# A change to a kernel

A Trainium2 kernel in raw Bass. Each change is traced through the code before it is run; then its result is given, and at the end why.

## The inputs

From the reference program:

~~~python
D_MODEL = 1024
BATCH = 1
SEQ = 256
DEPTH = 2
GRID_W = 64
CTX_LEN = 256
Q_BLOCK = 128
ROPE_BASE = 10000.0
EPS = 1e-6
MLA_HEADS = 8
MLA_NOPE = 64
MLA_ROPE = 32
MLA_QK = MLA_NOPE + MLA_ROPE
MLA_V = 64
MLA_Q_RANK = 384
MLA_KV_RANK = 256
GQA_HEADS = 8
GQA_KV_HEADS = 2
GQA_GROUP = GQA_HEADS // GQA_KV_HEADS
GQA_DIM = 64
FOUR_GROUPS = 4
FOUR_GROUP_DIM = 128
FOUR_WIDTH = FOUR_GROUPS * FOUR_GROUP_DIM
D_FF = 2816
CONV_W = 3
N_BRANCH = 3
KV_COLS = MLA_KV_RANK + MLA_ROPE + 2 * GQA_KV_HEADS * GQA_DIM
Q_COLS = MLA_Q_RANK + GQA_HEADS * GQA_DIM
FOUR_START = KV_COLS + Q_COLS
GATE_START = FOUR_START + FOUR_WIDTH
IN_COLS = GATE_START + N_BRANCH * D_MODEL
A_HEADS = 8
A_HEAD_DIM = 64
A_WIDTH = A_HEADS * A_HEAD_DIM
DILATED_PATTERNS = ((128, 1), (512, 4), (2048, 16))
A_HALF_STEPS = 64
A_BLOCK = 64
REL_BUCKETS = 32
REL_MAX_DISTANCE = 1024
B_HEADS = 4
B_KEY_DIM = 128
B_VAL_DIM = 256
B_K_WIDTH = B_HEADS * B_KEY_DIM
B_V_WIDTH = B_HEADS * B_VAL_DIM
CHUNK = 32
def setup_inputs(seed=0):
    out = dict(first_inputs(seed))
    for name, value in second_inputs(seed + 1).items():
        if name != "x":
            out[name + "_2"] = value
    return out
def setup_inputs(seed=0):
    import zlib
    import numpy as np
    out = dict(_drawn_inputs(seed))
    spreads = {}
    factors = {'ctx': 2.968,
     'b_mod': 3.808,
     'g_norm1': 8.0,
     'g_norm2': 6.056,
     'g_cq': 8.0,
     'g_ckv': 8.0,
     'g_qn_mla': 8.0,
     'g_kn_mla': 8.0,
     'g_qn_gqa': 8.0,
     'g_kn_gqa': 8.0,
     'conv_b': 8.0,
     'gla_gate_up_2': 2.674,
     'gla_gate_bias_2': 7.741,
     'gla_norm_2': 28.764,
     'hgrn_lower_bounds_2': 8.0,
     'hgrn_norm_2': 25.542,
     'rel_bias_2': 8.0}
    for name, (base, spread) in spreads.items():
        noise = np.random.default_rng([zlib.crc32(name.encode()), seed]).standard_normal(out[name].shape)
        drawn = base * np.exp(spread * noise) if base else spread * noise
        out[name] = __import__('jax').numpy.asarray(drawn.astype(out[name].dtype))
    for name, factor in factors.items():
        out[name] = (out[name] * factor).astype(out[name].dtype)
    return out
~~~

## The kernel

This version passes the check below. Parts that the changes do not touch are left out, as marked.

~~~python
from contextlib import ExitStack
import concourse.bass as bass
import numpy as np
from concourse import mybir
F32 = mybir.dt.float32
F32R = mybir.dt.float32r
U32 = mybir.dt.uint32
ALU = mybir.AluOpType
ACT = mybir.ActivationFunctionType
AX = mybir.AxisListType
P = 128
D = 1024
# ... lines 13 to 17 left out
HEADS = 8
NOPE, ROPE, MLA_QK, MLA_V = 64, 32, 96, 64
Q_RANK, KV_RANK = 384, 256
GQA_KV, GQA_DIM = 2, 64
AT_CKV, AT_KROPE, AT_KG, AT_VG = 0, 256, 288, 416
AT_CQ, AT_QG, AT_FOUR, AT_GATE = 544, 928, 1440, 1952
# ... lines 24 to 29 left out
KF = D_FF // P
# ... lines 31 to 76 left out
class Units:
    def __init__(self):
        self.turn, self.made, self.reads = 0, 0, [0] * GEMM_BANKS
# ... lines 80 to 85 left out
    def event(self):
        self.made += 1
        return self.made_now()
    def made_now(self):
        return self.made if self.loop is None else self.loop[0] * self.loop[1] + self.made
# ... lines 91 to 93 left out
    def enter(self, i, banks, events):
# ... lines 95 to 97 left out
        self.loop = (i, events, per, self.made, list(self.reads))
    def leave(self, times):
        _, events, per, made, reads = self.loop
        assert self.made - made == events and [a - b for a, b in zip(self.reads, reads)] == per
        self.made = made + times * events
        self.reads = [r + times * p for r, p in zip(reads, per)]
        self.loop = None
class Tally:
    def __init__(self, sem):
        self.sem, self.n, self.loop = sem, 0, None
    def next(self, by=1):
        self.n += by
        return self.now()
# ... lines 111 to 119 left out
class Ring:
    def __init__(self, sems):
        self.n, self.landed = 0, [Tally(s) for s in sems]
    def next(self, loads=1):
        s = self.n % RING
        self.n += 1
        return s, self.landed[s].next(16 * loads)
# ... lines 127 to 137 left out
GQA_HEADS_OF = {"k": GQA_KV, "q": HEADS}
# ... lines 139 to 148 left out
def two_block_kernel(nc, a, out):
    ctx = ExitStack()
    with ctx:
# ... lines 152 to 292 left out
        scores_done, max_done, exp_done = sem("scores_done"), sem("max_done"), sem("exp_done")
        pT_done, pT_copied, biased = sem("pT_done"), sem("pT_copied"), sem("biased")
# ... lines 295 to 315 left out
        def _(pe):
# ... lines 317 to 319 left out
            seen = {s: Tally(s) for s in (xn_ready, h_ready, h_even, sums_ready, nrm_ready, gqa_ready, exp_done, pT_copied, biased, m_done,
                                          qe_ready, kd_ready, qd_ready, span2_ready, span3_ready, o_sq, y_ready)}
            sent = {s: Tally(s) for s in (scores_done, pT_done)}
            def weights(loads=1):
                s, v = ring.next(loads)
                pe.wait_ge(landed[s], v)
                return raw_w[:, s, :]
            def release():
                slot_release.append(("mm", u.made))
            def split_weights(k, n, loads=1):
                ring.next(loads)
                p = fine.n % PAIRS
                pe.wait_ge(fine_ready, fine.next())
# ... lines 333 to 346 left out
            def seen_next(s, by=1):
                pe.wait_ge(s, seen[s].next(by))
# ... lines 349 to 360 left out
            def transposes(ins, parts_in=P, width=P):
                ps = begin()
                for j, blk in enumerate(ins):
                    w = blk.shape[1]
                    mm = nc.tensor.transpose(ps[0:w, j * width:j * width + parts_in], blk, ident[0:parts_in, 0:parts_in])
                end(mm)
# ... lines 367 to 458 left out
            def project(l):
# ... lines 460 to 464 left out
                projected.append(u.made)
# ... lines 466 to 469 left out
                        at, d = GAIN_AT[kind, which], GQA_DIM if which else MLA_QK
                        mm = nc.tensor.transpose(ps[0:d, j * P:(j + 1) * P], g_rows[:, l, at:at + d], ident[:, :])
                    end(mm)
            def latents(l):
                for t in range(4):
                    seen_next(xn_ready)
                    transposes([lat_n[:, t % 2, k * P:(k + 1) * P] for k in range(2)])
                    if t < items_of(l):
                        transposes([lat_n[:, t % 2, k * P:(k + 1) * P] for k in range(2, 5)])
                latents_turned.append(u.made)
                if l == 0:
                    gain_transposes()
            def mla_transposes(kind, t, src, copied):
                if kind == "k" or t < ROPED_TILES:
                    seen_next(nrm_ready)
                else:
                    for b, n in copied:
                        pe.wait_ge(bank_read[b], n)
                for h0 in range(0, HEADS, 4):
                    transposes([src[:, h * MLA_QK:(h + 1) * MLA_QK] for h in range(h0, h0 + 4)])
            def gqa_transposes(kind, t):
                seen_next(gqa_ready)
                transposes([turned_gqa_in[:, j * P:(j + 1) * P] for j in range(GQA_HEADS_OF[kind] // GQA_KV)])
            def heads_prep(l):
                tiles = prep_tiles(l)
                def products(kind, t):
                    if (kind, t) == ("q", 0):
                        pe.wait_ge(uq_loaded, 16 * (l + 1))
                    copied = []
                    for half in range(2):
                        if kind == "k":
                            latent_product(latkv, t, w_ukv_sb, 2, 512, 512 * half)
                        else:
                            latent_product(latq, t, w_uq_sb, 3, 384, 384 * half)
                        b = (u.turn - 1) % GEMM_BANKS
                        copied.append((b, u.reads[b]))
                    return copied
                evacuated()
                pe.wait_ge(ukv_loaded, 16 * (l + 1))
                following = products(*tiles[0])
                for s, (kind, t) in enumerate(tiles):
                    copied = following
                    if s + 1 < len(tiles):
                        following = products(*tiles[s + 1])
                    if l == 0:
                        mod_chunk()
                    mla_transposes(kind, t, raw[s % 2], copied)
                    gqa_transposes(kind, t)
            def attend(l):
                evacuated()
                pe.wait_ge(zeros_ready, GQA_KV * (4 + 2 * l))
                def keys_of(i):
                    return (0, 4) if i < 32 else (2, 2)
                def score(i):
                    t, br, h = i // 16, i // 8 % 2, i % 8
                    d, kh = (P, HEADS) if br else (MLA_QK, h)
                    k0, nk = keys_of(i)
                    return (qT[t][0:d, br, h, :], kT[0:d, kh, k0 * P:(k0 + nk) * P])
                def value(i, kt):
                    br, h = i // 8 % 2, i % 8
# ... lines 530 to 539 stand in the diff
                            pe.wait_ge(scores_read, base + i - 1)
                        q, k = score(i)
                        nc.tensor.matmul(pb[4 + J % 2][:, 0:keys_of(i)[1] * P], q, k, start=True, stop=True).then_inc(scores_done, 1)
                    if 2 <= i < heads + 2:
                        J = sent[pT_done].next()
                        pe.wait_ge(exp_done, J)
                        if J > 2:
                            pe.wait_ge(pT_copied, J - 2)
                        for kt in range(keys_of(i - 2)[1]):
                            mm = nc.tensor.transpose(pb[6 + J % 2][:, kt * P:(kt + 1) * P],
# ... lines 550 to 568 stand in the diff
                evacuated(reads)
                ps = begin()
                for l in range(DEPTH):
                    for use, sec in enumerate((2, 5)):
                        blk = mod_t[:, l, sec * KD:(sec + 1) * KD, :].rearrange("p k s -> p (k s)")
                        j = 2 * l + use
                        mm = nc.tensor.transpose(ps[0:2 * KD, j * P:(j + 1) * P], blk, ident[:, :])
                end(mm)
            def fourier(l, among):
                pe.wait_ge(dft_loaded, 16 * (l + 1))
                times = items_of(l) // 2 * FOUR_GROUPS
                copied = []
                for j in range(times + 1):
                    if j < times:
                        s, g = divmod(j, FOUR_GROUPS)
                        ps = begin()
                        b = (u.turn - 1) % GEMM_BANKS
                        for i in range(2):
                            mm = nc.tensor.matmul(ps[:, 0:2 * WAVES], proj[:, 2 * s + i, AT_FOUR + g * P:AT_FOUR + (g + 1) * P],
                                                  dft_l[:, i, :], start=(i == 0), stop=(i == 1))
                        end(mm)
                        copied.append((b, u.reads[b]))
                    if j >= 1:
                        b, n = copied[j - 1]
                        pe.wait_ge(bank_read[b], n)
                        ps = begin()
                        for i in range(2):
                            at = slice(i * WAVES, (i + 1) * WAVES)
                            mm = nc.tensor.matmul(ps[:, at], dft_d[:, i, :], pr[:, (j - 1) % 2, at], start=True, stop=True,
                                                  skip_group_check=True)
                        end(mm)
                    if among and j == 2:
                        among()
            def merge(l):
                turned = list(u.reads)
                n = items_of(l) * P
                def gate(pieces):
                    ps = begin()
                    for k, (w, r) in enumerate(pieces):
                        mm = three(ps[:, 0:n], [v[:, r, :] for v in w], [v[:, k, 0:n] for v in hT], k == 0, k == KD - 1)
                        if r == MERGE_ROWS - 1:
                            end(mm)
                    end(mm)
                with pe.Fori(0, KD // 2) as i:
                    enter_loop(i, 12, 14, [3, 4, 3, 4], True)
                    for _ in range(2):
                        first = split_weights(MERGE_ROWS, P, 3)
                        for b in range(2):
                            gate([(first, 8 * b + k) for k in range(KD)])
                        second = split_weights(MERGE_ROWS, P, 4)
                        gate([(first, 16), (first, 17)] + [(second, k) for k in range(6)])
                        evacuated(turned)
                        pe.wait_ge(o_ready, 8 * l + 2 * items_of(l))
                        for b in range(3):
                            ps = begin()
                            for k in range(4):
                                o, acts = ps[:, 0:n], [v[:, k, 0:n] for v in foT]
                                if b < 2:
                                    o = o.rearrange("p (t c) -> p t c", c=P)
# ... lines 628 to 666 left out
            def ffn_down(l):
                nt = items_of(l)
                made = seen[m_done].n
                parts_n = len(DOWN_ROWS)
                with pe.Fori(0, D // WIDE) as i:
                    enter_loop(i, nt, parts_n - 1 + nt, [1] * parts_n, True)
                    k0, accs = 0, []
                    for part, rows in enumerate(DOWN_ROWS):
                        w = split_weights(rows, WIDE)
                        pe.wait_ge(m_done, made + k0 + rows)
                        for t in range(nt):
                            if part == 0:
                                accs.append(begin())
                            mm = token_rows(accs[t][:, :], mT_parts, k0, t, w, rows, WIDE, part == 0, part == parts_n - 1)
# ... lines 681 to 684 left out
                        k0 += rows
                    leave_loop(D // WIDE)
                seen[m_done].next(KF)
# ... lines 688 to 735 left out
            def scan_scores(d):
# ... lines 737 to 747 left out
                for j, (h, t) in enumerate(tiles):
                    c = h * SEQ + t * P
                    for pair in range(2):
                        sk, tq = [CHUNK * (2 * pair + side) for side in (older, newer)]
# ... lines 752 to 762 left out
                for h in range(GROUP):
                    sk, tq = [h * SEQ + P * side for side in (older, newer)]
# ... lines 765 to 767 left out
            def scan_out(V, v, banks, scored):
                evacuated(scored)
                units = GROUP * V // P
                for un in range(units):
                    h, vh = divmod(un, V // P)
# ... lines 773 to 800 left out
            def out_last(rest):
                part = OUT_PARTS - 1
                for t in range(2):
                    for half, accs in enumerate((held, rest)):
                        if t == 0 and half == 0:
                            w = [split_weights(WIDE_ROWS, WIDE)]
                        elif t == 0:
                            ring.next()
                            pe.wait_ge(fine_ready, fine.next())
# ... lines 810 to 815 left out
            for _ in range(4):
                features()
                second_begun.append(u.made)
# ... lines 819 to 832 left out
            heads_loop(2 * HEADS,
                       lambda i: (qaT[(i % 2) * 64:(i % 2) * 64 + 64, i % HEADS // 2, i // HEADS * P:(i // HEADS + 1) * P],
                                  kaT[(i % 2) * 64:(i % 2) * 64 + 64, i % HEADS // 2, :]),
                       lambda i, kt: va[:, kt, i % HEADS * 64:i % HEADS * 64 + 64], pr2, prT2, lambda i: (0, 2), biased,
# ... lines 837 to 891 left out
        def _(act):
# ... lines 893 to 896 left out
            seen = {s: Tally(s) for s in (x_done, h_ready, h_even, raw_ready, ssh_ready, max_done, pT_done, mid_ready, lng_ready,
                                          f_ready, d_ready, scan_read, ln_root, y_ready)}
            sent = {s: Tally(s) for s in (exp_done, pT_copied)}
# ... lines 900 to 913 left out
            def step(ins):
                ins.then_inc(act_done, 1)
                done.next()
# ... lines 917 to 922 left out
            def seen_next(s, by=1):
                act.wait_ge(s, seen[s].next(by))
# ... lines 925 to 927 left out
            def split(size, loads=1, ahead=0):
                s, v = ring.next(loads)
# ... lines 930 to 933 left out
                coarse.next()
            def split_last(scanned):
                s, v = ring.next()
# ... lines 937 to 939 left out
                coarse.next()
# ... lines 941 to 945 left out
            def mod_chunk(last=False):
                if mod_chunks[0]:
                    skip()
                if not last:
                    ring.next()
# ... lines 951 to 965 left out
            def norm(l, second, nt, updates):
# ... lines 967 to 971 left out
                before = seen[h_ready].n
# ... lines 973 to 1005 left out
                if second:
                    seen[h_even].next()
                    seen[h_ready].next()
                else:
                    seen[h_ready].next(nt)
# ... lines 1011 to 1067 left out
            def heads_prep(l):
# ... lines 1069 to 1091 left out
                    nc.scalar.activation(squared[0], raw[s % 2], ACT.Square).then_inc(sq_ready, 1)
                    at, n = (AT_KG, GQA_KV * GQA_DIM) if kind == "k" else (AT_QG, HEADS * GQA_DIM)
                    nc.scalar.activation(squared[1][:, 0:n], proj[:, t, at:at + n], ACT.Square).then_inc(sq_ready, 1)
                def roots_of(kind):
                    seen_next(ssh_ready)
                    for which in range(2):
                        heads, d = (GQA_HEADS_OF[kind], GQA_DIM) if which else (HEADS, MLA_QK)
                        scale, e = (1.0 / d, 0) if kind == "k" else (1.0, 1 + which)
                        m = nc.scalar.activation(small[:, 16 + 8 * which:16 + 8 * which + heads],
                                                 small[:, 8 * which:8 * which + heads],
                                                 ACT.Sqrt, scale=scale, bias=eps[:, e:e + 1])
                        if which:
                            m.then_inc(rsh_ready, 1)
                        else:
                            step(m)
                def turned_mla(kind, t):
                    gain = 2 * int(kind == "k") + int(t < ROPED_TILES)
                    for h0 in range(0, HEADS, 4):
                        dst = kT[:, h0:h0 + 4, t * P:(t + 1) * P] if kind == "k" else qT[t][:, 0, h0:h0 + 4, :]
                        b, ps = take()
                        read(nc.scalar.activation(dst[0:MLA_QK], ps[0:MLA_QK, :].rearrange("p (h t) -> p h t", h=4), ACT.Identity,
                                                  scale=gain_cols[0:MLA_QK, l, gain:gain + 1]), b)
                def turned_gqa(kind, t):
                    def copy(dst, src, rows_of):
                        if t < ROPED_TILES:
                            return nc.scalar.copy(dst, src)
                        gain = 4 + int(kind == "k")
                        return nc.scalar.activation(dst, src, ACT.Identity, scale=gain_cols[rows_of, l, gain:gain + 1])
                    b, ps = take()
                    if kind == "k":
                        read(copy(kT[:, HEADS, t * P:(t + 1) * P], ps[:, 0:P], slice(0, P)), b)
                    else:
                        per = HEADS // GQA_KV
                        for g in range(GQA_KV):
                            rows_of = slice(g * GQA_DIM, (g + 1) * GQA_DIM)
                            m = copy(qT[t][rows_of, 1, g * per:(g + 1) * per, :],
                                     ps[rows_of, :].rearrange("p (h t) -> p h t", h=per), rows_of)
                            if g < GQA_KV - 1:
                                step(m)
                        read(m, b)
                raw_of(0)
                squares_of(0)
                for s, (kind, t) in enumerate(tiles):
                    roots_of(kind)
                    if s + 1 < len(tiles):
                        raw_of(s + 1)
                        squares_of(s + 1)
                    if l == 0:
                        mod_chunk()
                    turned_mla(kind, t)
                    turned_gqa(kind, t)
            def attend(l):
                p = coarse.n % PAIRS
                o_rows.append(view(SPLIT + (2 * PAIRS - 1 - p) * SLOT, 2, 512))
                def after(g, b, n):
                    act.wait_ge(bank_read[b], n)
                    t, half = divmod(g, 2)
                    nc.scalar.copy(oT[0][:, t, 4 * half:4 * half + 4, :],
                                   o_rows[l][:, half, :].rearrange("p (k n) -> p k n", k=4)).then_inc(o_coarse, 1)
# ... lines 1151 to 1158 stand in the diff
                        seen_next(max_done)
                        if i >= 2:
                            act.wait_ge(pT_done, J - 2)
                        src = pb[4 + J % 2][:, 0:nk] if s_in is None else s_in[:, J % 2, 0:nk]
                        at = 88 if scaled else 48
                        nc.scalar.activation(p_sb[:, J % 2, 0:nk], src, ACT.Exp, bias=small[:, at + J % 4:at + 1 + J % 4],
                                             scale=q_scale[:, i // 16, i % 16:i % 16 + 1] if scaled else 1.0,
                                             accum_out=small[:, 16 + i % 16:17 + i % 16]).then_inc(exp_done, 1)
                    if 2 <= i < heads + 2:
                        nk = keys_of(i - 2)
                        J = sent[pT_copied].next()
                        act.wait_ge(pT_done, J)
# ... lines 1171 to 1187 stand in the diff
                for j in range(times + 1):
                    if j < times:
                        b, ps = take()
                        read(nc.scalar.copy(pr[:, j % 2, 0:2 * WAVES], ps[:, 0:2 * WAVES]), b)
                    if j == 1:
                        split(SLOT, 3)
                    if j >= 1:
                        b, ps = take()
                        if j >= 3:
                            b0, n0 = turned[j - 3]
                            act.wait_ge(bank_read[b0], n0)
                        turned.append((b, u.reads_now(b)))
                        nc.scalar.copy(odd_waves[:, (j - 1) % 2, :], ps[:, WAVES:2 * WAVES]).then_inc(odd_ready, 1)
                    if among and j == 2:
                        among()
            def merge(l):
                n = items_of(l) * P
                act.wait_ge(gates_saved, 16)
                with act.Fori(0, KD // 2) as i:
                    u.enter(i, 12, 14)
                    ring.enter(i, [4, 3, 4, 3])
                    coarse.enter(i, 4)
                    for f in range(2):
                        split(SLOT, 4)
                        for br in range(3):
                            if br == 2:
                                u.event()
                                split(SLOT, 3)
                            b, ps = take()
                            b1 = (u.turn - 4) % GEMM_BANKS
                            act.wait_ge(bank_read[b1], u.reads_now(b1))
                            read(nc.scalar.activation(sg[:, br, 0:n], ps[:, 0:n], ACT.Sigmoid), b)
                        skip(3)
                    for c in (u, ring, coarse):
                        c.leave(KD // 2)
            def mix_out(l):
                for c in range(D // WIDE):
                    split(CHUNK8)
                    u.event()
                    split(CHUNK8)
                    skip(items_of(l))
            def ffn_up(l):
                ns = items_of(l) // 2
                n = items_of(l) * P
                def middle(acc, j, c):
                    b, ps = take()
                    nc.scalar.activation(acc[:, j, 0:n], ps[:, 0:n], ACT.Identity,
                                         scale=cols[:, 2 * l, bass.ds(c + T_TAP1, 1)],
                                         bias=cols[:, 2 * l + 1, bass.ds(c + T_CONVB, 1)]).then_inc(conv_mid, 1)
                    return b, u.reads_now(b)
                def pair(f, used):
                    split(CHUNK8)
                    act.wait_ge(mid_ready, used)
                    taps = [middle(conv_a, j, f + j) for j in range(2)]
                    split(CHUNK8)
                    for j, (b, v) in enumerate(taps):
                        act.wait_ge(bank_read[b], v)
                        nc.scalar.activation(conv_a[:, j, 0:n], conv_a[:, j, 0:n], ACT.Silu).then_inc(silu_done, 1)
                    for j in range(2):
                        middle(conv_v, j, f + j + KF)
                times = D_FF // COLS // 2
                m0 = seen[mid_ready].n
# ... lines 1250 to 1258 left out
                seen[mid_ready].next(KF)
# ... lines 1260 to 1273 left out
            seen[mid_ready].next()
# ... lines 1275 to 1284 left out
            [ring.next() for _ in range(RING)]
# ... lines 1286 to 1290 left out
            for l in range(DEPTH):
# ... lines 1292 to 1307 left out
                seen[y_ready].next(KD)
# ... lines 1309 to 1343 left out
            def scan_norm(banks, scale, bufs=norm_bufs[0]):
                osb, osq, _ = bufs
                seen_next(scan_read)
                if bufs is norm_bufs[0]:
                    act.wait_ge(y_ready, seen[y_ready].n)
# ... lines 1349 to 1355 left out
            def scan_root(V, bufs=norm_bufs[0]):
                b, ps = take()
                read(nc.scalar.activation(bufs[2], ps[:, :], ACT.Sqrt, scale=1.0 / V, bias=eps[:, 3:4]), b)
                seen[y_ready].next()
# ... lines 1360 to 1363 left out
            def out_tail(following):
                split(CHUNK8)
                scanned = u.made
# ... lines 1367 to 1421 left out
            seen[y_ready].next(2)
# ... lines 1423 to 1449 left out
            def values(g):
                return c_in[g % 2][:, C_V, :].rearrange("p (t n) -> p t n", t=2)
# ... lines 1452 to 1456 left out
            tokens_out(values(0))
# ... lines 1458 to 1465 left out
            for g in range(C_GROUPS):
# ... lines 1467 to 1484 left out
                if more:
                    tokens_out(values(g + 1))
# ... lines 1487 to 1496 left out
        def _(dve):
# ... lines 1498 to 1501 left out
            seen = {s: Tally(s) for s in (roots_ready, sq_ready, rsh_ready, scores_done, exp_done, silu_done, conv_mid,
                                          h_coarse, h_even, odd_ready, act_coarse, abs_ready, kd_ready, qd_ready)}
            n_x, n_max, n_bias = [0], [0], [0]
# ... lines 1505 to 1514 left out
            def step(ins):
                ins.then_inc(dve_done, 1)
                done.next()
# ... lines 1518 to 1526 left out
            def seen_next(s, by=1):
                dve.wait_ge(s, seen[s].next(by))
# ... lines 1529 to 1532 left out
            def fine_elsewhere(size):
                pool_fines.append((slots[0] % RING, coarse.n % PAIRS, size, coarse.n + 1))
                slots[0] += 1
                given[0] = coarse.next()
            def fine(size):
# ... lines 1538 to 1542 left out
                dve.wait_ge(coarse_ready, coarse.next())
                nc.vector.tensor_tensor(w_fi[:, p, 0:size], raw_w[:, s, 0:size], w_co[:, p, 0:size].bitcast(F32),
                                        ALU.subtract).then_inc(fine_ready, 1)
            def fine_of(acts, k0, k, t0, t):
                b, ps = take()
                seen_next(act_coarse)
                read(nc.vector.tensor_tensor(acts[1][:, k0:k0 + k, t0:t0 + t],
                                             ps[:, 0:k * t].rearrange("p (k t) -> p k t", k=k),
                                             acts[0][:, k0:k0 + k, t0:t0 + t].bitcast(F32), ALU.subtract), b)
# ... lines 1552 to 1557 left out
            def made(unit):
                dve.wait_ge(gemm_done, unit[1])
                return unit[0], pb[unit[0]]
            def mod_out(unit, l, c, n):
                b, ps = made(unit)
# ... lines 1563 to 1573 left out
            def mod_chunk(units=None, last=False):
                units = units or mod_units(last)
                if filled[0] > FIRST_MOD:
                    mod_out(units[0], *divmod(filled[0] - 1, MOD_CHUNKS), 1)
                if not last:
                    slots[0] += 1
                    filled[0] += 1
                    b, ps = made(units[-1])
# ... lines 1582 to 1600 left out
            def norm(l, second, nt, first=None, started=0):
                used = []
                if second:
# ... lines 1604 to 1615 left out
                    seen[h_even].next()
# ... lines 1617 to 1628 left out
            def norm_out(l, t, second, used, unit=None):
# ... lines 1630 to 1632 left out
                b, ps = made(unit)
# ... lines 1634 to 1649 left out
                if second and t % 2 == 0:
                    nc.vector.tensor_copy(hT[0][:, 4:8, at], affine[:, t % 2, 4:8, :]).then_inc(h_half, 1)
                    seen[h_coarse].next()
# ... lines 1653 to 1693 left out
            def latents(l):
                full = items_of(l)
                used = []
                def turned(t):
# ... lines 1698 to 1706 left out
                    used.append(u.made)
                for t in range(4):
# ... lines 1709 to 1711 left out
                    if t >= 1:
                        turned(t - 1)
                turned(3)
                if l == 0:
                    skip(DEPTH)
            def heads_prep(l):
                tiles = prep_tiles(l)
                def sums_of(kind):
                    for which in range(2):
                        heads, d = (GQA_HEADS_OF[kind], GQA_DIM) if which else (HEADS, MLA_QK)
                        seen_next(sq_ready)
                        m = nc.vector.tensor_reduce(small[:, 8 * which:8 * which + heads],
                                                    squared[which][:, 0:heads * d].rearrange("p (h d) -> p h d", h=heads),
# ... lines 1725 to 1729 left out
                def rotate(dst, src, table, heads, half):
                    ra, rb = [rope_p[:, j].rearrange("p (h f e) -> p h f e", h=heads, f=2) for j in range(2)]
                    for part, factor in ((ra, 0), (rb, 1)):
                        by = table[:, factor:factor + 1, :].rearrange("p o (f e) -> p o f e", f=2).to_broadcast([P, heads, 2, half])
# ... lines 1734 to 1741 left out
                def rotate_gqa(s):
                    kind, t = tiles[s]
                    heads, at = (GQA_KV, AT_KG) if kind == "k" else (HEADS, AT_QG)
                    src = proj[:, t, at:at + heads * GQA_DIM].rearrange("p (h f e) -> p h f e", h=heads, f=2)
                    out = turned_gqa_in[:, 0:heads * GQA_DIM]
                    half = GQA_DIM // 2
                    table = rope_gqa[:, int(kind == "k"), 2 * t:2 * t + 2, :]
                    ra, rb = [rope_t[:, j, 0:heads * GQA_DIM].rearrange("p (h f e) -> p h f e", h=heads, f=2) for j in range(2)]
                    for part, factor in ((ra, 0), (rb, 1)):
                        by = table[:, factor:factor + 1, :].rearrange("p o (f e) -> p o f e", f=2).to_broadcast([P, heads, 2, half])
                        step(nc.vector.tensor_tensor(part, src, by, ALU.mult))
                    settle()
                    ov = out.rearrange("p (a g f e) -> p f g a e", g=GQA_KV, f=2, e=half)
                    av, bv = [v.rearrange("p (g a) f e -> p f g a e", g=GQA_KV) for v in (ra, rb)]
                    step(nc.vector.tensor_tensor(ov[:, 0], av[:, 0], bv[:, 1], ALU.subtract))
                    return nc.vector.tensor_tensor(ov[:, 1], av[:, 1], bv[:, 0], ALU.add)
                def over_heads(v, heads, d):
                    return v.rearrange("p (h o) -> p h o", o=1).to_broadcast([P, heads, d])
                before = None
                skip(2)
                if l == 0:
                    dve.wait_ge(gains_ready, 1)
                dve.wait_ge(tables_ready, 4 * (l + 1))
                for s, (kind, t) in enumerate(tiles):
                    roped = t < ROPED_TILES
                    sums_of(kind)
                    if s + 1 < len(tiles):
                        skip(2)
                    chunk = mod_units() if l == 0 else None
                    skip(2)
                    turning = later()
                    if roped:
                        m = rotate_mla(s)
                        if kind == "k":
                            step(m)
                        else:
                            m.then_inc(nrm_ready, 1)
                    if before:
                        dve.wait_ge(gemm_done, before[1])
                    if roped:
                        m = rotate_gqa(s)
                        if kind == "k":
                            step(m)
                        else:
                            m.then_inc(gqa_ready, 1)
                    elif kind == "q":
                        src = proj[:, t, AT_QG:AT_QG + HEADS * GQA_DIM]
                        nc.vector.tensor_copy(turned_gqa_in.rearrange("p (a g d) -> p g a d", g=GQA_KV, d=GQA_DIM),
                                              src.rearrange("p (g a d) -> p g a d", g=GQA_KV, d=GQA_DIM)).then_inc(gqa_ready, 1)
                    seen_next(rsh_ready)
                    if kind == "q":
                        step(nc.vector.reciprocal(q_scale[:, t, :], small[:, 16:32]))
                    else:
                        link(nc.vector.reciprocal(small[:, 64:74], small[:, 16:26]))
                        heads = raw[s % 2].rearrange("p (h d) -> p h d", h=HEADS)
                        nc.vector.tensor_tensor(heads, heads, over_heads(small[:, 64:72], HEADS, MLA_QK), ALU.mult).then_inc(nrm_ready, 1)
                        keys = turned_gqa_in[:, 0:GQA_KV * GQA_DIM].rearrange("p (h d) -> p h d", h=GQA_KV)
                        src = keys if roped else proj[:, t, AT_KG:AT_KG + GQA_KV * GQA_DIM].rearrange("p (h d) -> p h d", h=GQA_KV)
                        nc.vector.tensor_tensor(keys, src, over_heads(small[:, 72:74], GQA_KV, GQA_DIM), ALU.mult).then_inc(gqa_ready, 1)
                    if chunk:
                        mod_chunk(chunk)
                    before = turning
                settle()
            def attend(l):
                def after(g, b, ps):
                    if g >= 2:
                        dve.wait_ge(o_ready, 8 * l + g - 1)
                    read(nc.vector.tensor_tensor(o_rows[l][:, g % 2, :], o_raw[:, g % 2].rearrange("p k n -> p (k n)"), ps[:, :],
                                                 ALU.mult), b)
# ... lines 1811 to 1818 stand in the diff
                        dve.wait_ge(scores_done, J)
                        src = pb[4 + J % 2][:, 0:keys_of(i)]
                        if bias is not None:
                            if i >= 2:
                                dve.wait_ge(exp_done, J - 2)
                            nc.vector.scalar_tensor_tensor(out=s_sb[:, J % 2, :], in0=src, scalar=A_DIM ** -0.5, in1=bias(i),
                                                           op0=ALU.mult, op1=ALU.add).then_inc(biased, 1)
                            n_bias[0] += 1
                            dve.wait_ge(biased, n_bias[0])
                            src = s_sb[:, J % 2, :]
                        largest = nc.vector.tensor_reduce(small[:, 48 + J % 4:49 + J % 4], src, AX.X, ALU.max, negate=True)
                        if scaled:
                            link(largest)
# ... lines 1832 to 1846 stand in the diff
                        if k == 3:
                            b, ps = take()
                            for b0, n in copied[-4:]:
                                dve.wait_ge(bank_read[b0], n)
                            after(g, b, ps)
                    if i in fills:
                        fill()
            def fourier(l, among):
                times = items_of(l) // 2 * FOUR_GROUPS
                for j in range(times + 1):
                    if j < times:
                        skip()
                    if j >= 1:
                        s, g = divmod(j - 1, FOUR_GROUPS)
                        b, ps = take()
                        y = waves[:, (j - 1) % 2, :]
                        even, odd = ps[:, 0:WAVES], odd_waves[:, (j - 1) % 2, :]
                        seen_next(odd_ready)
                        step(nc.vector.tensor_tensor(y[:, 0:WAVES], even, odd, ALU.add))
                        link(nc.vector.tensor_tensor(y[:, WAVES:SEQ], even[:, WAVES - 2:0:-1], odd[:, WAVES - 2:0:-1], ALU.subtract))
                        read(split_here([v[:, g, s * SEQ:(s + 1) * SEQ] for v in foT], y), b)
                    if j == 2:
                        fine(SLOT)
                    if among and j == 2:
                        among()
            def merge(l):
                n = items_of(l) * P
                dve.wait_ge(o_ready, 8 * l + 2 * items_of(l))
                with dve.Fori(0, KD // 2) as i:
                    u.enter(i, 12, 14)
                    done.enter(i, 6)
                    coarse.enter(i, 4)
                    for f in range(2):
                        fine(SLOT)
                        sigmoids = []
                        for br in range(3):
                            b = u.bank()
                            u.event()
                            sigmoids.append((b, u.reads_now(b)))
                        u.event()
                        fine(SLOT)
                        y = y_sum[:, f, 0:n]
                        for br in range(3):
                            b, ps = take()
                            dve.wait_ge(bank_read[sigmoids[br][0]], sigmoids[br][1])
                            dst = tmp[:, br - 1, 0:n] if br else y
                            read(nc.vector.tensor_tensor(dst, sg[:, br, 0:n], ps[:, 0:n], ALU.mult), b)
                            dve.wait_ge(bank_read[b], u.reads_now(b))
                            if br:
                                link(nc.vector.tensor_tensor(y, y, dst, ALU.add))
                        split_here([v[:, bass.ds(i * 2 + f, 1), 0:n] for v in yT],
                                   y.rearrange("p (o t) -> p o t", o=1)).then_inc(y_ready, 1)
                    for c in (u, done, coarse):
                        c.leave(KD // 2)
                slots[0] += 4 * (KD // 2 - 1)
            def add_to_x(use, t, c, s, b, ps, k):
                gates, pieces = gate_b[use], piece[use]
                read(nc.vector.tensor_tensor(pieces[:, k % 2, :], ps[:, 0:WIDE], gates[:, s, bass.ds(c, WIDE)], ALU.mult), b)
                dve.wait_ge(bank_read[b], u.reads_now(b))
# ... lines 1906 to 1925 left out
            def ffn_up(l):
# ... lines 1927 to 1953 left out
                with dve.Fori(0, times) as i:
                    counts = (u, done, coarse, seen[conv_mid], seen[silu_done])
# ... lines 1956 to 1958 left out
                    seen[conv_mid].enter(i, 8)
                    seen[silu_done].enter(i, 4)
# ... lines 1961 to 2101 left out
            def scan_scores(d):
# ... lines 2103 to 2108 left out
                made(later())
# ... lines 2110 to 2142 left out
            def out_tail(l, norm, rest, following):
# ... lines 2144 to 2150 left out
                dve.wait_ge(coarse_ready, coarse.next())
# ... lines 2152 to 2237 left out
            for scan in range(4):
                grp, d = divmod(scan, 2)
# ... lines 2240 to 2321 left out
        def _(pool):
# ... lines 2323 to 2354 left out
            def weight_fine():
                s, p, size, n = next(given)
# ... lines 2357 to 2369 left out
            def even_fine(l):
                before, made = 4 + 8 * l, 2 * l
                for j in range(items_of(l) // 2):
# ... lines 2373 to 2375 left out
                    pool.wait_ge(h_half, made + j + 1)
# ... lines 2377 to 2379 left out
            heads = 0
            for l in range(DEPTH):
# ... lines 2382 to 2406 left out
                pool.wait_ge(scores_done, heads + 1)
                pool.dma_start(dft_l, a["c_dft_l"].rearrange("(t p) n -> p t n", p=P)).then_inc(dft_loaded, 16)
                for g in range(2 * items_of(l)):
                    t, half = divmod(g, 2)
                    at = slice(4 * half, 4 * half + 4)
                    pool.wait_ge(o_coarse, 8 * l + g + 1)
                    if half == 0:
                        pool.wait_ge(scores_done, heads + 16 * t + 12)
                    nc.gpsimd.tensor_tensor(oT[1][:, t, at, :], o_rows[l][:, half, :].rearrange("p (k n) -> p k n", k=4),
                                            oT[0][:, t, at, :].bitcast(F32), ALU.subtract).then_inc(o_ready, 1)
                heads += 16 * items_of(l)
# ... lines 2418 to 2433 left out
                made = KF * l
# ... lines 2435 to 2441 left out
                pool.wait_ge(mid_ready, made + 2)
                coarse(0)
                with pool.Fori(0, KF - 1) as i:
                    pool.wait_ge(mid_coarse, i + (made + 1))
                    pool.wait_ge(mid_ready, i + (made + 3))
                    coarse(i + 1)
                    fine(i)
                pool.wait_ge(mid_coarse, made + KF)
# ... lines 2450 to 2467 left out
            pool.wait_ge(scores_done, heads + 8)
# ... lines 2469 to 2473 left out
        def _(sp):
# ... lines 2475 to 2553 left out
            early, late = (1, 2), (0, 3, 4)
            order = [(part, 0) for part in early]
            for g in range(C_GROUPS):
                order += [(part, g) for part in late] + [(part, g + 1) for part in early if g + 1 < C_GROUPS]
# ... lines 2558 to 2620 left out
~~~

## The check

Each version is built for the chip and then run in the instruction-level simulator with its race detector on. The run must end, and the outputs must be finite and agree with the reference within bounds. A version can fail by a data race, a semaphore race, a deadlock, NaN or inf, wrong values, a read of memory that it has not written, or a refusal by the build. The simulator fills memory that was never written with NaN and refuses most reads of bytes that still belong to an earlier tile.

## Change 1, to the kernel above

~~~diff
--- before.py
+++ after.py
@@ -530,10 +530,16 @@
                     at = AT_VG + (h // 4) * 64 if br else (AT_CKV if h < 4 else AT_CQ) + (h % 4) * 64
                     return proj[:, kt, at:at + 64]
                 heads_loop(16 * items_of(l), score, value, pr, prT, keys_of, exp_done, mod_chunk, MOD_FILLS if l == 0 else (), sums_t)
+            def values(value, i, k0, kt, nk, ps, pT_sb, J):
+                for side in range(2):
+                    mm = nc.tensor.matmul(ps[64 * side:64 * side + 64, 0:P], value(i + side, k0 + kt),
+                                          pT_sb[:, (J - 1 + side) % 4, kt * P:(kt + 1) * P], start=(kt == 0), stop=(kt == nk - 1))
+                return mm
             def heads_loop(heads, score, value, p_sb, pT_sb, keys_of, scores_read, fill, fills, sums):
                 base = seen[scores_read].n
                 seen[scores_read].next(heads)
-                for i in range(heads + 3):
+                late = not fills
+                for i in range(heads + 3 + late):
                     if i < heads:
                         J = sent[scores_done].next()
                         if i >= 2:
@@ -550,19 +556,20 @@
                                                      p_sb[:, J % 2, kt * P:(kt + 1) * P], ident[:, :])
                         mm.then_inc(pT_done, 1)
                     if i >= 4 and i % 2 == 0:
-                        J = seen[pT_copied].next(2)
-                        pe.wait_ge(pT_copied, J)
+                        Jv = seen[pT_copied].next(2)
+                        pe.wait_ge(pT_copied, Jv)
                         ps = begin()
                         k0, nk = keys_of(i - 4)
-                        for kt in range(nk):
-                            for side in range(2):
-                                mm = nc.tensor.matmul(ps[64 * side:64 * side + 64, 0:P], value(i - 4 + side, k0 + kt),
-                                                      pT_sb[:, (J - 1 + side) % 4, kt * P:(kt + 1) * P],
-                                                      start=(kt == 0), stop=(kt == nk - 1))
+                        for kt in range(nk // 2 if late else nk):
+                            mm = values(value, i - 4, k0, kt, nk, ps, pT_sb, Jv)
+                    if late and i >= 5 and i % 2 == 1:
+                        for kt in range(nk // 2, nk):
+                            mm = values(value, i - 5, k0, kt, nk, ps, pT_sb, Jv)
+                    if i >= 4 + late and (i - late) % 2 == 0:
                         end(mm)
-                        if i % 8 == 2:
+                        if (i - late) % 8 == 2:
                             seen_next(sums_ready)
-                            transposes([sums[:, (i - 4) // 8 % 2, k * P:(k + 1) * P] for k in range(4)])
+                            transposes([sums[:, (i - 4 - late) // 8 % 2, k * P:(k + 1) * P] for k in range(4)])
                     if i in fills:
                         fill()
             def gate_transposes(reads):
@@ -1151,8 +1158,8 @@
                 heads_loop(16 * items_of(l), pr, prT, lambda i: 512 if i < 32 else 256, None, mod_chunk,
                            MOD_FILLS if l == 0 else (), after, True)
             def heads_loop(heads, p_sb, pT_sb, keys_of, s_in, fill, fills, after, scaled=False):
-                made = []
-                for i in range(heads + 4):
+                made, lag = [], 4 if fills else 5
+                for i in range(heads + lag):
                     if i < heads:
                         nk = keys_of(i)
                         J = sent[exp_done].next()
@@ -1171,17 +1178,17 @@
                         if i >= 6:
                             act.wait_ge(gemm_done, made[(i - 6) // 2])
                         nc.scalar.copy(pT_sb[:, J % 4, 0:nk], pb[6 + J % 2][:, 0:nk]).then_inc(pT_copied, 1)
-                    if i >= 4 and i % 2 == 0:
+                    if i >= lag and (i - lag) % 2 == 0:
                         skip()
                         made.append(u.made)
-                        if i % 8 == 2:
+                        if (i - lag) % 8 == 6:
                             b = u.bank()
                             turned = (b, u.reads_now(b))
                             u.event()
                     if i in fills:
                         fill()
-                    if i >= 11 and i % 8 == 3:
-                        after((i - 11) // 8, *turned)
+                    if i >= 7 + lag and (i - lag) % 8 == 7:
+                        after((i - 7 - lag) // 8, *turned)
             def fourier(l, among):
                 times = items_of(l) // 2 * FOUR_GROUPS
                 turned = []
@@ -1811,8 +1818,8 @@
                 heads_loop(16 * items_of(l), lambda i: 512 if i < 32 else 256, o_raw, sums_t, None,
                            mod_chunk, MOD_FILLS if l == 0 else (), after, True)
             def heads_loop(heads, keys_of, raw_o, sums, bias, fill, fills, after, scaled=False):
-                n0, copied = n_max[0], []
-                for i in range(heads + 3):
+                n0, copied, lag = n_max[0], [], 4 if fills else 5
+                for i in range(heads + lag - 1):
                     if i < heads:
                         n_max[0] += 1
                         J = n_max[0]
@@ -1832,15 +1839,15 @@
                             largest = nc.vector.tensor_tensor(small[:, 88 + J % 4:89 + J % 4], small[:, 48 + J % 4:49 + J % 4],
                                                               q_scale[:, i // 16, i % 16:i % 16 + 1], ALU.mult)
                         largest.then_inc(max_done, 1)
-                    if i >= 9 and i % 8 == 1:
-                        g = (i - 9) // 8
-                        dve.wait_ge(exp_done, n0 + i - 1)
+                    if i >= 5 + lag and (i - lag) % 8 == 5:
+                        g = (i - 5 - lag) // 8
+                        dve.wait_ge(exp_done, n0 + 8 * g + 8)
                         link(nc.vector.reciprocal(small[:, 32:40], small[:, 16 + 8 * (g % 2):24 + 8 * (g % 2)]))
                         shares = small[:, 32:40].rearrange("p (h o) -> p h o", o=1).to_broadcast([P, HEADS, 64])
                         nc.vector.tensor_copy(sums[:, g % 2, :].rearrange("p (h d) -> p h d", h=HEADS),
                                               shares).then_inc(sums_ready, 1)
-                    if i >= 4 and i % 2 == 0:
-                        g, k = divmod((i - 4) // 2, 4)
+                    if i >= lag and (i - lag) % 2 == 0:
+                        g, k = divmod((i - lag) // 2, 4)
                         b, ps = take()
                         read(nc.vector.tensor_copy(raw_o[:, g % 2, k, :], ps[:, 0:P]), b)
                         copied.append((b, u.reads_now(b)))
~~~

### Trace

**Step 1. Inventory.**
- PE `values`: new helper holding the value matmuls for one `kt` and both sides.
- PE `heads_loop`: new `late = not fills`, loop length `heads + 3 + late`.
- PE product: `Jv` replaces `J`. When late, the first half of the `kt` range is issued at even i, and the rest, `end` and the sums transposes at the next odd i. Touches GEMM banks, `pT_sb`, `gemm_done`, `sums_ready`.
- ACT `heads_loop`: `lag` 4 or 5 shifts `skip`, `made`, the sums event and `after`.
- DVE `heads_loop`: `lag` shifts the reciprocal, the share copy, the raw copies and `after`. The `exp_done` target is rewritten.

**Step 2. Non-late path (fills not empty).** `late` is False, so the length is `heads + 3`. The even branch issues all `nk`, `end` runs at even i >= 4, and the sums transposes run at i % 8 == 2. ACT and DVE have lag 4: `(i - 4) % 8 == 6` is i % 8 == 2; `i >= 11`, i % 8 == 3 is kept; DVE has i >= 9, i % 8 == 1, length `heads + 3`. With i = 8g + 9, the target `n0 + 8g + 8` equals the old `n0 + i - 1`. This path is identical to the old one.

**Step 3. Does the second half use the right operands?** At i=4, Jv=2 and slots are (1+side)%4 = 1, 2, the slots of heads 0 and 1. At i=5 the score branch and the transpose branch rebind `J`, but the second half uses `Jv`, still 2. `ps`, `k0` and `nk` are set only in the even branch; `k` from `score` is a different name. `value(i - 5 + side, ...)` gives heads 0 and 1. With nk=4, kt is 0,1 then 2,3; with nk=2, 0 then 1. `start` occurs once at kt 0 and `stop` once at nk-1. Each product is complete.

**Step 4. Is the open accumulation disturbed?** Between the halves PE writes `pb[4 + J % 2]` (scores) and `pb[6 + J % 2]` (transposes). The product sits in a bank given by `begin()`, counted modulo `GEMM_BANKS`. The constant's value is left out; heads loops already kept a product apart from banks 4 to 7. The Trainium skill's PSUM page says a first matmul clears bits only in its own bank and quadrants. No second `begin()` falls between, since late mode has no fills and the sums transposes follow `end(mm)`. The sides write partitions 0-63 and 64-127, disjoint quadrants, so side 1's start leaves side 0 alone.

**Step 5. Can ACT overwrite `pT_sb` before the deferred half reads it?** Slots turn modulo 4. Head 4 is copied at ACT i=6 into head 0's slot, after `act.wait_ge(gemm_done, made[(i - 6) // 2])`, i.e. made[0]. With lag 5, made[0] is appended at i=5 and counts the product whose `end` is at PE i=5, after both halves. Head 5 (i=7) uses made[0] again. Head 6 (i=8) uses made[1], appended at i=7. At the last copy, i=heads+1, the index is heads/2-3, appended at i=heads-1. No index is missing, and the wait covers both halves.

**Step 6. Event order per group.** PE for group 0: products end at i=5, 7, 9, 11, then the sums transposes at i=11 ((11-1)%8==2). ACT: `skip` at 5, 7, 9, 11, then `u.bank()` and `u.event()` at 11 ((11-5)%8==6). DVE: takes at 5, 7, 9, 11 with k=0..3, and the second `take()` at 11. The orders agree. The sums index on PE is (11-5)//8 = 0, and DVE's g is (10-10)//8 = 0. For group 1, PE's index at i=19 is 14//8 = 1 and DVE's g at i=18 is 1.

**Step 7. Tails.** The last PE trip is i=heads+3, with heads a multiple of 8: the first half of the last pair is at heads+2, the second half at heads+3, and (i-1)%8==2 fires the transposes. `keys_of(heads-2)` is in range. DVE's last trip is also heads+3 (k=3), with the reciprocal at heads+2. ACT's last is heads+4, where (i-5)%8==7 calls `after` for the last group. Counts: heads/2 products and heads/8 sums on all three engines.

**Step 8. Deadlock around early trips.** PE i=5 needs `scores_read` base+4, exp of head 3, and `pT_copied` 2; ACT provides these by i=3. DVE at i=5 first gives max 5, then waits for that product. PE i=6 needs five exps, done by ACT i=4 (or five `biased`). ACT i=6 waits for made[0], already ahead of PE's score 6 in program order. No cycle.

**Step 9. Deadlock at a group end.** DVE i=10 waits for exp count 8, available from ACT i=7, then raises `sums_ready`. PE i=11 needs exp count 10 (ACT i=9) and `pT_copied` 8 (ACT i=9), then `sums_ready`. DVE i=11 takes the product and sums banks. ACT i=12 waits for DVE's `bank_read` in `after`; DVE i=11 needs nothing from ACT's later trips. At DVE i=27, g=2 waits for `o_ready` 8l+1, which Pool gives after ACT i=12 and scores 12. All earlier, so nothing circles.

**Step 10. Buffers whose readers moved later.** `small[:, 16 + i % 16]`: group 0 is read at DVE i=10; the overwrite by exp of head 16 needs max 17 from DVE i=16, after the linked reciprocal. `sums[:, 0]` is rewritten at DVE i=26, long after DVE's take of the group-0 transposes at i=11. `raw_o` has two groups; DVE waits for its own `bank_read` values before `after`. The rewrite at i=21 follows `after(0)` at i=11, whose read result ACT had waited for at i=12.

**Step 11. Pool's `scores_done, heads + 16 * t + 12`.** Score 16t+11 no longer implies the last product and the sums transposes of group 2t. Pool also waits for `o_coarse`, which ACT raises only after DVE read the sums bank, which follows both. The write of `oT[1]` is therefore still ordered after them. ACT's and DVE's writes of `oT[0]` and `o_rows` only move later, behind the same waits.

**Step 12. Second-block call.** Its fills arguments and its `after` on each engine are left out, as is what follows Pool's `scores_done, heads + 8`. Printed lines show no disagreement. PE, ACT and DVE each derive lateness from their own `fills`; in `attend` the arguments printed for ACT and DVE match PE's `MOD_FILLS if l == 0 else ()`.

**Step 13. Legality.** The matmul operands, shapes and banks are unchanged. The boolean `late` acts as 0 or 1 in range and modulo.

**Step 14. Weighing.** No fault is found. The riskiest access is the deferred half's read of `pT_sb` against ACT's next copy; `act.wait_ge(gemm_done, made[(i - 6) // 2])` closes it because the event is raised by `end(mm)` after the second half. The remaining risk is the left-out second-block arguments. The forecast is a pass.

Verdict before the run: it passes the check (chance of passing: 87 in 100).

### Result

The version passed the check.

## Why change 1 passed

A near version failed with a data race:

~~~text
RaceCondition: Single-core race (core 0)
WRITE(region3) without proper synchronization with prior op READ(region3) which is PE instruction #4885, but this WRITE is only synchronized with PE instructions through #4875.
Prior Instruction I-4177 :  PE Matmult out=[dt.float32@bank1_set:[[512, 64], [1, 128]]] in=[dt.float32@region3_set+22912:[[24576, 128], [1, 128]], dt.float32@region3_set+12096:[[24576, 128], [1, 64]]] start_tensor_calc=False stop_tensor_calc=False tile_size=(128, 64) tile_position=(0, 0) 
[cut]
~~~

From that version to this one:

~~~diff
--- before.py
+++ after.py
@@ -557,13 +557,13 @@
                         mm.then_inc(pT_done, 1)
                     if i >= 4 and i % 2 == 0:
-                        J = seen[pT_copied].next(2)
-                        pe.wait_ge(pT_copied, J)
+                        Jv = seen[pT_copied].next(2)
+                        pe.wait_ge(pT_copied, Jv)
                         ps = begin()
                         k0, nk = keys_of(i - 4)
                         for kt in range(nk // 2 if late else nk):
-                            mm = values(value, i - 4, k0, kt, nk, ps, pT_sb, J)
+                            mm = values(value, i - 4, k0, kt, nk, ps, pT_sb, Jv)
                     if late and i >= 5 and i % 2 == 1:
                         for kt in range(nk // 2, nk):
-                            mm = values(value, i - 5, k0, kt, nk, ps, pT_sb, J)
+                            mm = values(value, i - 5, k0, kt, nk, ps, pT_sb, Jv)
                     if i >= 4 + late and (i - late) % 2 == 0:
                         end(mm)
~~~

The late product is split over two trips, and between its halves the score branch and the transpose branch rebind `J`. The name `Jv` keeps the waited count. At i=5 in a fresh loop, `Jv` is 2, so both halves read slots 1 and 2 of `pT_sb`, heads 0 and 1. ACT refills those slots at i=6 and 7, behind `act.wait_ge(gemm_done, made[(i - 6) // 2])`. With `lag` 5, `made[0]` is the count raised by `end(mm)` after the second half.

In the near version, `J` at i=5 is 4, the transpose count, so the second half reads slots 3 and 0. PE has waited only for `pT_copied` 2, and the copies into those slots are the third and fourth. At i=7, `J` is 6: slots 1 and 2 are read while ACT's fifth and sixth copies wait, of the product events, only for `made[0]`.

The message names a matmul on 64 output columns of the array at position (0, 0), with start and stop both False. With four key tiles that fits side 0, `kt` 2, the first matmul of the second half. Its read is not covered by the later write's wait (#4885 against #4875). The writer is cut off; it is likely ACT's `nc.scalar.copy(pT_sb...)`. The rule comes from the code's slot arithmetic and the message.

On a chip. No chip run of this version is shown, and a pass in the simulator leaves that open.

The trace in hindsight. The forecast was right. Step 3 decided it: it saw that both branches rebind `J` and that the second half uses `Jv`, still 2. Step 5 supplied the other half, the refill behind `made[(i - 6) // 2]`; its indices recount correctly, down to heads/2-3 at i=heads+1.

Steps 6 to 11 recount correctly, including the reciprocal at i=10, the sums transposes at i=11 and Pool's count 16t+12.

Step 4 rested on the value of `GEMM_BANKS`, which is left out, and step 12 on the second block's unprinted arguments. The pass settles for the simulator that the banks do not clash and that the three engines agree on lateness there.

To carry over. When one trip's work is split so that its tail runs in a later trip, check every Python name the tail uses for a rebinding in between. Then check that the event guarding buffer reuse is counted after the tail.
